# A change to a kernel

A Trainium2 kernel in raw Bass. Each change is traced through the code before it is run; then its result is given, and at the end why.

## The inputs

From the reference program:

~~~python
D_MODEL = 1024
BATCH = 1
SEQ = 512
DEPTH = 2
GRID_W = 64
CTX_LEN = 256
N_EVEN = (DEPTH + 1) // 2
N_ODD = DEPTH // 2
RNN_WIDTH = D_MODEL // 2
LRU_HEADS = 8
LRU_HEAD_DIM = RNN_WIDTH // LRU_HEADS
LRU_CONV = 4
LRU_C = 8.0
LRU_A_MIN = 0.9
LRU_A_MAX = 0.999
HYENA_WIDTH = D_MODEL // 2
HYENA_ORDER = 2
HYENA_SHORT_CONV = 3
FILTER_EMB = 33
FILTER_HIDDEN = 64
HYENA_DECAY_TARGET = 1e-2
HYENA_FAST_PCT = 0.3
HYENA_SLOW_PCT = 1.5
HYENA_SHIFT = 0.05
IN_WIDTH = 2 * RNN_WIDTH + (HYENA_ORDER + 1) * HYENA_WIDTH
CONF_KERNEL = 31
N_EXPERTS = 16
EC_CAPACITY = 2
EXPERT_FF = 1024
N_MOD = 6
EPS = 1e-6
DEPTH_2 = 1
N_MIXERS = 4
MIX_WIDTH = 256
HEAD_DIM = 64
N_HEADS = 4
NORM_EPS = 1e-6
NEG_INF = -1e30
GDN_CONV = 4
GDN_CHUNK = 64
SG_CHUNK = 128
SG_GROUPS = 4
SG_GROUP_DIM = MIX_WIDTH // SG_GROUPS
RWKV_DECAY_RANK = 64
RWKV_A_RANK = 64
RWKV_GN_EPS = 64e-5
RW_WIDTH = 3 * MIX_WIDTH + RWKV_DECAY_RANK + RWKV_A_RANK
NSA_KV_DIM = HEAD_DIM
NSA_CMP_LEN = 32
NSA_SEL_BLOCK = 64
def setup_inputs(seed=0):
    out = dict(first_inputs(seed))
    for name, value in second_inputs(seed + 1).items():
        if name != "x":
            out[name + "_2"] = value
    return out
def setup_inputs(seed=0):
    import zlib
    import numpy as np
    out = dict(_drawn_inputs(seed))
    spreads = {}
    factors = {'conv_a_b': 2.772,
     'lru_br': 51.932,
     'lru_bi': 27.395,
     'conv_b_b': 6.671,
     'filt_freq': 2.904,
     'cf_b1': 8.0,
     'cf_dw_b': 7.293,
     'cf_ln_b': 8.0,
     'cf_b2': 8.0,
     'sg_ln_gain_2': 4.685,
     'sg_ln_bias_2': 32.819,
     'sg_b_s_2': 3.004,
     'rw_w_up_2': 3.293,
     'rw_a0_2': 5.545,
     'rw_k_k_2': 136.26,
     'rw_k_a_2': 3.283,
     'rw_gn_bias_2': 8.0,
     'nsa_cmp_pos_2': 4.99,
     'gdn_norm_2': 2.736,
     'rw_gn_gain_2': 2.978}
    for name, (base, spread) in spreads.items():
        noise = np.random.default_rng([zlib.crc32(name.encode()), seed]).standard_normal(out[name].shape)
        drawn = base * np.exp(spread * noise) if base else spread * noise
        out[name] = jnp.asarray(drawn.astype(out[name].dtype))
    for name, factor in factors.items():
        out[name] = (out[name] * factor).astype(out[name].dtype)
    return out
~~~

## The kernel

This version passes the check below. Parts that the changes do not touch are left out, as marked.

~~~python
import itertools
import math
import numpy as np
import concourse.bass as bass
from concourse import mybir
F32 = mybir.dt.float32
ALU = mybir.AluOpType
ACT = mybir.ActivationFunctionType
AXX = mybir.AxisListType.X
P = 128
T = 512
D = 1024
# ... lines 13 to 26 left out
GRID_W = 64
# ... lines 28 to 31 left out
NCMP = T // 16 - 1
# ... lines 33 to 39 left out
QKV, GZ, SU, SV, SZ, RK, RZ, NQ, NKV, NZ, NPROJ = 0, 6, 8, 10, 12, 14, 21, 23, 25, 28, 30
# ... lines 41 to 108 left out
    rows = [p % 32 == 8 * i + 4 * (np.arange(P)[None, :] // 64) for i in range(4)]
# ... lines 110 to 136 left out
class Kernel:
# ... lines 138 to 157 left out
        self.bank = [nc.alloc_psum_tensor(f"bank{i}", [P, 512], F32) for i in range(8)]
# ... lines 159 to 164 left out
    def up(self, sem, name=None, step=1):
        s = self.sem(sem)
        self.count[sem] += step
        if name is not None:
            assert name not in self.counted, name
            self.counted[name] = (sem, self.count[sem])
        return s, step
    def at(self, name):
        sem, value = self.known[name] if self.known else ("vector", 1)
        return self.sem(sem), value
    def vec(self, ins, name=None):
        ins.then_inc(*self.up("vector", name))
        self.nc.vector.wait_ge(self.sems["vector"], self.count["vector"])
    def act(self, ins, name=None):
        ins.then_inc(*self.up("scalar", name))
        self.nc.scalar.wait_ge(self.sems["scalar"], self.count["scalar"])
    def mm(self, out, lhsT, rhs, start=True, stop=True):
        return self.nc.tensor.matmul(out, lhsT, rhs, start=start, stop=stop, skip_group_check=True)
    def turn(self, out, in_, n=P):
        return self.nc.tensor.transpose(out, in_, self.con("ident", 0, n, 0, n))
# ... lines 185 to 195 left out
    def blocks(self, name, i):
# ... lines 197 to 230 left out
def strips_tensor(k, name, c, kd, src, b):
# ... lines 232 to 234 left out
        ins = k.mm(k.bank[b][32 * g:32 * g + 32, 0:P], k.con("ones", 0, 32), src[:, g * P:(g + 1) * P], c == 0, c == kd - 1)
    ins.then_inc(*k.up("tensor", f"{name}.sum{c}"))
# ... lines 237 to 241 left out
def strips_vector(k, name, kd, b, i=0, eps=EPS):
    v, r = k.nc.vector, k.RT[:, i, :]
    v.wait_ge(*k.at(f"{name}.sum{kd - 1}"))
# ... lines 245 to 249 left out
    rows = k.RT[:, i, :] if rows is None else rows
# ... lines 251 to 264 left out
        k.vec(v.scalar_tensor_tensor(out=dst(c), in0=src(c), scalar=k.GA[:, slot, c:c + 1], in1=k.bank[b][:, :],
                                     op0=ALU.mult, op1=ALU.mult), f"{name}.scaled{c}")
# ... lines 267 to 273 left out
    for _ in stream:
# ... lines 275 to 285 left out
def project_steps(k, name, sources, free=(None, None)):
    p = k.nc.sync
    for i, src in enumerate(sources):
        last = f"{name}.mm{i - 2}" if i >= 2 else free[i]
        if last:
            p.wait_ge(*k.at(last))
# ... lines 292 to 381 left out
def pair_vector(k, f, name, i, gate, last, between=None):
# ... lines 383 to 414 left out
def dwconv_vector(k, dst, src, n, wname, w0, stride, ntap, lead, bname=None, b0=0, name=None):
    v, last = k.nc.vector, [j for j in range(ntap) if j != lead][-1]
# ... lines 417 to 421 left out
    for j in range(ntap):
        d = j - lead
        if d:
            lo, hi = max(0, -d), min(n, n - d)
# ... lines 426 to 441 left out
        k.vec(v.scalar_tensor_tensor(out=tmp3, in0=tmp3, scalar=1.0 / d, in1=tmp2, op0=ALU.add, op1=ALU.mult))
    k.vec(v.scalar_tensor_tensor(out=tmp, in0=tmp3, scalar=1.0, in1=tmp, op0=ALU.add, op1=ALU.mult))
    k.vec(v.tensor_scalar(x, x, 0.0, None, ALU.max))
    k.vec(v.scalar_tensor_tensor(out=x, in0=tmp, scalar=2.0, in1=x, op0=ALU.mult, op1=ALU.add), f"{name}.softplus")
# ... lines 446 to 452 left out
def adaln_sync(k, wm, lo, hi, free=()):
    p, slots = k.nc.sync, wm.shape[1]
    for n in range(lo, hi):
# ... lines 456 to 458 left out
        elif n - lo < len(free):
            p.wait_ge(*k.at(free[n - lo]))
        src = k.a["w_mod"][layer].rearrange("(k p) c -> k p c", p=P)[j % KD][:, (j // KD) * 2048:(j // KD + 1) * 2048]
        p.dma_start(wm[:, (n - lo) % slots, :], src).then_inc(*k.up(f"wm{lo}_{(n - lo) % slots}", f"ad.w{n}", 16))
# ... lines 463 to 479 left out
def turned_tensor(k, g, rows):
# ... lines 481 to 483 left out
        ins = k.turn(k.bank[4 + g % 2][:, j * P:(j + 1) * P], rows[:, j * P:(j + 1) * P])
    ins.then_inc(*k.up("tensor", f"ad.turned{g}"))
# ... lines 486 to 499 left out
def mods_vector(k, g):
    v, layer, i = k.nc.vector, g // 3, g % 3
    v.wait_ge(*k.at(f"ad.turned{g}"))
    turned = k.bank[4 + g % 2][:, :].rearrange("p (j q r) -> p q j r", q=4, r=32)
# ... lines 504 to 508 left out
    for _ in range(n):
# ... lines 510 to 514 left out
        self.both = at.sb("filt_both", [P, RW])
# ... lines 516 to 526 left out
        at = Place(k.nc, k.base)
# ... lines 528 to 575 left out
    for _ in range(count):
# ... lines 577 to 598 left out
    for c, _ in enumerate(rms_tensor(k, "rx", KD, T, 6)):
# ... lines 600 to 602 left out
    for j, _ in enumerate(bins_tensor(k, f, 0)):
# ... lines 604 to 607 left out
    for _ in taps_tensor(k, f, 1):
# ... lines 609 to 611 left out
    for _ in range(count):
        k.mm(k.bank[b][:, 0:NFIRST - 1], k.con("ones"), k.C[:, 0:NFIRST - 1])
def taps_tensor(k, f, o):
    t, bank = k.nc.tensor, k.bank
    for n in range(2):
# ... lines 617 to 623 left out
        cols = slice(n * P, (n + 1) * P)
# ... lines 625 to 631 left out
def bins_tensor(k, f, o):
    t, bank = k.nc.tensor, k.bank
    t.wait_ge(*k.at(f"sp.parts{o}.1"))
    for j in range(9):
# ... lines 636 to 638 left out
        if j < 8:
            part = f.parts[:, (0, 1, 2, 3)[j // 2], :, :]
# ... lines 641 to 657 left out
    k.vec(v.scalar_tensor_tensor(out=dst, in0=q, scalar=-c1, in1=dst, op0=ALU.mult, op1=ALU.add))
    k.vec(v.scalar_tensor_tensor(out=dst, in0=q, scalar=-(2 * math.pi - c1), in1=dst, op0=ALU.mult, op1=ALU.add))
    k.vec(v.tensor_scalar(dst, dst, 3.1415925, -3.1415925, ALU.min, ALU.max), name)
def opening_vector(k, m, f):
    v, bank, SPL = k.nc.vector, k.bank, k.SPL
# ... lines 663 to 699 left out
def mean_vector(k, name, kd, n, r, b):
    v = k.nc.vector
    v.wait_ge(*k.at(f"{name}.sum{kd - 1}"))
# ... lines 703 to 711 left out
    v, bank, q, parts = k.nc.vector, k.bank, f.q, f.parts
# ... lines 713 to 730 left out
    k.vec(k.nc.vector.scalar_tensor_tensor(out=dst, in0=src, scalar=k.GA[:, slot, c:c + 1], in1=r, op0=ALU.mult, op1=ALU.mult),
          f"{name}.scaled{c}")
def opening_scalar(k, m, f):
# ... lines 734 to 751 left out
    s.wait_ge(*k.at(f"rc.sum{KD - 1}"))
# ... lines 753 to 765 left out
def squares_scalar(k, name, src, chunks, n):
    s = k.nc.scalar
    for c in chunks:
        if c >= 2:
            s.wait_ge(*k.at(f"{name}.sum{c - 2}"))
# ... lines 771 to 783 left out
def block_sync(k, n):
    if n >= 2:
        k.nc.sync.wait_ge(*k.at(f"in{n - 2}.mm"))
    k.nc.sync.dma_start(k.W[:, n % 2, :, :], k.blocks("w_in", BLOCKS[n])).then_inc(*k.up(f"w{n % 2}", f"in{n}.w", 16))
def block_tensor(k, n, b, last=None):
    t = k.nc.tensor
    t.wait_ge(*k.at(f"in{n}.w"))
    if last:
        t.wait_ge(*k.at(last))
    for c in range(KD):
        ins = k.mm(k.bank[b][:, :], k.W[:, n % 2, c, :], k.H[:, c, :], c == 0, c == KD - 1)
# ... lines 795 to 801 left out
        ins = k.mm(k.bank[6][:, 0:TC], k.W[:, n % 2, c, :], m.xc[:, c, :], c == 0, c == KD - 1)
# ... lines 803 to 808 left out
def other_sync(k, m, u):
    p = k.nc.sync
    c, n, x, _, _ = unit_of(m, u)
# ... lines 812 to 816 left out
def unit_tensor(k, m, u):
    t, bank = k.nc.tensor, k.bank
    c, n, x, _, _ = unit_of(m, u)
# ... lines 820 to 831 left out
    s, bank = k.nc.scalar, k.bank
# ... lines 833 to 851 left out
    k.vec(v.scalar_tensor_tensor(out=s, in0=a, scalar=1.0, in1=s, op0=ALU.add, op1=ALU.mult))
    k.vec(v.scalar_tensor_tensor(out=h, in0=a, scalar=1.0, in1=h, op0=ALU.add, op1=ALU.mult))
# ... lines 854 to 870 left out
def hyena_turn_tensor(k, m, o):
    t, bank = k.nc.tensor, k.bank
# ... lines 873 to 882 left out
    ins.then_inc(*k.up("tensor", f"hy{o}.turned"))
def hyena_turn_scalar(k, m, o):
    k.nc.scalar.wait_ge(*k.at(f"hy{o}.turned"))
# ... lines 886 to 889 left out
    t, bank = k.nc.tensor, k.bank
# ... lines 891 to 901 left out
    v, bank, kf, sd = k.nc.vector, k.bank, m.kf, m.sd
# ... lines 903 to 915 left out
    t, bank = k.nc.tensor, k.bank
# ... lines 917 to 929 left out
    k.vec(v.scalar_tensor_tensor(out=front, in0=front, scalar=bias, in1=b[:, 0:TC], op0=ALU.mult, op1=ALU.add))
    k.vec(v.scalar_tensor_tensor(out=back, in0=back, scalar=bias, in1=b[:, 0:TC], op0=ALU.mult, op1=ALU.add))
# ... lines 932 to 936 left out
def out_sync(k, m, experts):
    p = k.nc.sync
    for i in range(KD):
# ... lines 940 to 954 left out
        p.dma_start(out_weights(k, m, i % 3), k.blocks("w_out", i)).then_inc(*k.up(f"wo{i % 3}", f"wo.w{i}", 16))
def out_half_tensor(k, m, i, q):
    for c in range(4 * q, 4 * q + 4):
        ins = k.mm(k.bank[4 + i % 4][:, :], out_weights(k, m, i % 3)[:, c, :], m.pr[:, 4 + c, :], c == 0, c == KD - 1)
# ... lines 959 to 984 left out
        k.vec(v.scalar_tensor_tensor(out=k.X[:, i, :], in0=k.bank[4 + i % 4][:, :], scalar=k.MOD[:, 0, 16 + i, 0:1],
                                     in1=k.X[:, i, :], op0=ALU.mult, op1=ALU.add), f"wo.out{i}")
# ... lines 987 to 992 left out
    rows = adaln_sync(k, m.filters.wm, KD, 2 * KD, [f"ad.row{n}" for n in (6, 7, 5)])
    for _ in range(3):
# ... lines 995 to 1004 left out
    rows = adaln_sync(k, m.wm, 2 * KD, NEARLY)
# ... lines 1006 to 1013 left out
        for _ in range(ROWS_WITH.get(n, 0)):
# ... lines 1015 to 1027 left out
    rows = adaln_tensor(k, m.wm, k.cs, 2 * KD, NEARLY, k.mrow)
# ... lines 1029 to 1061 left out
    rows = adaln_vector(k, 2 * KD, NEARLY)
# ... lines 1063 to 1125 left out
        L, at = f"_{layer}", Place(k.nc, k.base)
# ... lines 1127 to 1135 left out
        self.late, self.both = work[0:NE, 576:576 + CAP], work[0:NE, 640:640 + CAP]
# ... lines 1137 to 1141 left out
        self.pt, self.tok = k.R, k.mrow
# ... lines 1143 to 1162 left out
        up = [(i, q, e, j) for i in range(NPAIR) for e in range(2) for j in range(2) for q in (1, 3)]
# ... lines 1164 to 1185 left out
def experts_sync(k, m, early):
    p, last = k.nc.sync, len(m.order)
# ... lines 1188 to 1220 left out
def route_sums_tensor(k, m, c, squares):
# ... lines 1222 to 1230 left out
        ins = k.mm(b[:, P:P + NE], k.con("ones"), m.sh[:, :], False, True)
    ins.then_inc(*k.up("tensor", f"{m.name}.n.sum{c}"))
def route_tensor(k, m):
    t, bank, name = k.nc.tensor, k.bank, m.name
    t.wait_ge(*k.at(f"{name}.raw"))
    k.turn(bank[1][:, 0:P], m.raw[:, 0:P]).then_inc(*k.up("tensor", f"{name}.columns"))
# ... lines 1237 to 1241 left out
        ins = k.turn(bank[2][0:3 * NE, n * P:(n + 1) * P], flat[:, n * NE:(n + 3) * NE])
# ... lines 1243 to 1247 left out
    k.turn(bank[3][:, 0:NE], m.bars, NE).then_inc(*k.up("tensor", f"{name}.bars"))
# ... lines 1249 to 1266 left out
    s, bank, name = k.nc.scalar, k.bank, m.name
# ... lines 1268 to 1278 left out
def route_vector(k, m):
    v, bank, name, SM = k.nc.vector, k.bank, m.name, k.SM
    v.wait_ge(*k.at(f"{name}.n.sum{KD - 1}"))
# ... lines 1282 to 1334 left out
        ins = k.mm(b[:, 0:NE + 1], picked(m, i)[:, n, :, :].rearrange("p e c -> p (e c)"), m.told[:, n, :], n == 0, n == NT - 1)
# ... lines 1336 to 1344 left out
def give_vector(k, m, i):
    g = m.gate[:, i % 2, :]
    k.vec(k.nc.vector.tensor_scalar(m.pt[:, :], m.tok[:, :], g[:, 0:1], g[:, 1:2], ALU.is_equal, ALU.mult), f"{m.name}.pt{i}")
# ... lines 1348 to 1363 left out
def gather_tensor(k, m, i, h):
# ... lines 1365 to 1377 left out
    for c in range(4 * h, 4 * h + 4):
        dst = b[:, (c % 4) * P:(c % 4 + 1) * P]
        if fetched(i):
            ins = k.turn(dst, rows_of(m, i)[:, c * P:(c + 1) * P])
# ... lines 1382 to 1422 left out
def hidden_tensor(k, m, i, e):
    t, bank = k.nc.tensor, k.bank
    t.wait_ge(*k.at(f"{m.name}.hs{i}.{e}"))
    for c in range(4):
        ins = k.turn(bank[2 + e][:, c * P:(c + 1) * P], m.hs[:, e, c * P:(c + 1) * P])
    ins.then_inc(*k.up("tensor", f"{m.name}.hidden{i}.{e}"))
def hidden_scalar(k, m, i, e):
    k.nc.scalar.wait_ge(*k.at(f"{m.name}.hidden{i}.{e}"))
    k.act(k.nc.scalar.copy(m.hst[:, e, :, :], fm3(k.bank[2 + e][:, :], 4)), f"{m.name}.hst{i}.{e}")
def scatter_bank(k, i, c):
    return k.bank[4 + c % (4 if i == NPAIR - 1 else 2)]
def scatter_tensor(k, m, i, chunks=range(KD)):
    t, back = k.nc.tensor, 4 if i == NPAIR - 1 else 2
    t.wait_ge(*k.at(f"{m.name}.pt{i}"))
    for c in chunks:
# ... lines 1438 to 1440 left out
        k.mm(scatter_bank(k, i, c)[:, :], m.yy[:, c * P:(c + 1) * P], m.pt[:, :]).then_inc(
# ... lines 1442 to 1446 left out
        k.vec(v.scalar_tensor_tensor(out=k.X[:, c, :], in0=scatter_bank(k, i, c)[:, :], scalar=k.MOD[:, m.layer, 40 + c, 0:1],
                                     in1=k.X[:, c, :], op0=ALU.mult, op1=ALU.add), f"{m.name}.add{i}.{c}")
# ... lines 1449 to 1468 left out
def down_scalar(k, m, i, f):
    k.nc.scalar.wait_ge(*k.at(f"{m.name}.down{i}.{f}.1"))
    k.act(k.nc.scalar.copy(m.yy[:, 512 * f:512 * f + 512], k.bank[f][:, :]))
    for c in range(4 * f, 4 * f + 4):
        k.here_as(f"{m.name}.yy{i}.{c}", "scalar")
def down_part_scalar(k, m, i, f, g):
    o = 512 * f + 256 * g
    k.nc.scalar.wait_ge(*k.at(f"{m.name}.down{i}.{f}.1.{g}"))
    k.act(k.nc.scalar.copy(m.yy[:, o:o + 256], k.bank[1 + g][:, 0:256]))
# ... lines 1478 to 1480 left out
    t, bank = k.nc.tensor, k.bank
# ... lines 1482 to 1575 left out
        at = Place(k.nc, k.base)
        self.wm = at.sb("cf_wmod", [P, 8, 2048])
        low, at = at.then(), Place(k.nc, k.base + 14 * 8192)
# ... lines 1579 to 1585 left out
        self.rows = at.sb("cf_rows", [P, 512])
SEVEN = (1, 2, 3, 5, 6, 7)
EXPAND_BANKS = ((6, 7), (0, 1))
def expand_sync(k, m):
    for i in range(KD):
        if i >= 2:
            k.nc.sync.wait_ge(*k.at(f"c1.d{i - 2}"))
        for e in range(2):
            k.nc.sync.dma_start(m.fast.w[i % 2][:, e, :, :], k.blocks("cf_w1", i + KD * (1 - e))).then_inc(
# ... lines 1595 to 1633 left out
def expand_scalar(k, m):
    s, f, gs = k.nc.scalar, m.fast, m.gs
    for i in range(KD):
# ... lines 1637 to 1639 left out
        if i in SEVEN:
            k.act(s.copy(f.u[:, 1:3, :].rearrange("p e t -> p (e t)"), a[:, :]), f"c1.p{i}")
            s.wait_ge(*k.at(f"c1.b{i}"))
            k.act(s.copy(m.q[:, :], b[:, :]), f"c1.q{i}")
# ... lines 1644 to 1652 left out
def expand_vector(k, m):
    v, f, u, gs = k.nc.vector, m.fast, m.u, m.gs
    rows, half = T // GRID_W, (CF_K - 1) // 2
# ... lines 1656 to 1659 left out
    for i in range(KD):
# ... lines 1661 to 1675 left out
        k.vec(v.scalar_tensor_tensor(out=u[:, :], in0=m.v[:, :] if i in SEVEN else b[:, :], scalar=bias, in1=gs[:, :],
                                     op0=ALU.add, op1=ALU.mult), f"c1.mult{i}")
# ... lines 1678 to 1680 left out
        for d in range(-(rows - 1), rows):
            if d:
                lo, hi = max(0, -d * GRID_W), min(T, T - d * GRID_W)
                k.vec(v.scalar_tensor_tensor(out=y[:, lo:hi], in0=u[:, lo + d * GRID_W:hi + d * GRID_W], scalar=tap(d, i),
                                             in1=y[:, lo:hi], op0=ALU.mult, op1=ALU.add), f"cm.sq{i}" if d == rows - 1 else None)
def mixer1_sync(k, m, experts):
    rows = adaln_sync(k, m.wm, NEARLY, len(ROWS))
    for i, _ in enumerate(expand_sync(k, m)):
        for _ in range(2 if i < 4 else 0):
            next(rows)
    blocks = pairs_sync(k, m.fast, "c2", [k.blocks("cf_w2", c) for c in range(KD)], (f"c1.d{KD - 2}", f"c1.d{KD - 1}"))
    next(blocks)
    next(blocks)
# ... lines 1694 to 1696 left out
    for n in range(1, 5):
        k.nc.sync.wait_ge(*k.at(f"ad.row{NEARLY + KD + 2 * n - 1}"))
        unit_sync(k, experts, n)
        if n == 3:
            next(blocks)
    all_steps(blocks)
def mixer1_tensor(k, m, experts):
    t, bank = k.nc.tensor, k.bank
# ... lines 1705 to 1707 left out
    rows = adaln_tensor(k, m.wm, k.cs, NEARLY, len(ROWS), m.rows)
# ... lines 1709 to 1759 left out
def mixer1_vector(k, m, experts):
    v, bank = k.nc.vector, k.bank
# ... lines 1762 to 1765 left out
    v.wait_ge(*k.at(f"cm.sum{KD - 1}"))
# ... lines 1767 to 1790 left out
class Second:
    def __init__(self, k):
        at = Place(k.nc, k.base)
        self.pj = at.sb("proj2", [P, NPROJ, T])
        self.sl = at.sb("proj2_small", [96, T])
        self.ys = at.sb("mixer_out", [P, 8, T])
# ... lines 1797 to 1809 left out
        self.at, self.til, self.qt, self.aq, self.kh = (d.sb("delta_" + n, [P, 4, T]) for n in ("at", "til", "qt", "aq", "kh"))
        self.bv, self.aak, self.ark, self.vv, self.kv = (d.sb("delta_" + n, [P, 2, T]) for n in ("bv", "aak", "ark", "v", "kv"))
        self.lam = d.sb("delta_lam", [P, 4, NCH])
        self.z3, self.up = self.ys[:, 4, :], self.ys[:, 5, 0:256]
# ... lines 1814 to 1824 left out
        self.xc = n.sb("cmp_x", [P, 32, NCMP])
        self.hc = n.sb("cmp_h", [P, 32])
        self.sc = n.sb("scores", [P, 6, 512 + 384 + 32])
        self.pt = n.sb("scores_t", [P, 2, 8 * P])
# ... lines 1829 to 1831 left out
        self.mix = self.pj[:, 0:KD, :]
        self.wm = self.pj[:, 8:12, :].rearrange("p (s k) t -> p s (k t)", s=2).rearrange("p s (k c) -> p s k c", c=P)
        self.sg = self.pj[:, 12:20, :].rearrange("p (s q) t -> p s q t", s=2)
NPAIRS = NPROJ // 2
def fast_sync(k, m):
    p = k.nc.sync
    for i in range(NPAIRS):
        if i >= 2:
            p.wait_ge(*k.at(f"w2.d{i - 2}"))
        for e in range(2):
            p.dma_start(m.fw[:, i % 2, e, :, :], k.blocks("w_in_2", 2 * i + e)).then_inc(
# ... lines 1843 to 1879 left out
def fast_scalar(k, m):
    s, early = k.nc.scalar, early_scalar(k, m)
    s.wait_ge(*k.at("small.mm"))
    k.act(s.copy(m.sl[:, :], k.bank[6][0:96, :]), "small.raw")
    for i in range(1, NPAIRS):
# ... lines 1885 to 1888 left out
        k.act(s.copy(m.fu[:, 1 + i % 2, :], a[:, LOW]), f"w2.p{i}")
        next(early, None)
        s.wait_ge(*k.at(f"w2.c{i}"))
        k.act(s.copy(m.pj[:, 2 * i, LOW], a[:, LOW]), f"w2.c11.{i}")
# ... lines 1893 to 1901 left out
def fast_vector(k, m):
# ... lines 1903 to 1910 left out
    k.vec(v.tensor_copy(m.pj[:, 0, :], k.bank[0][:, :]), "w2.c11.0")
    small_vector(k, m)
    v.wait_ge(*k.at("w2.d0"))
    k.vec(v.tensor_copy(m.pj[:, 1, :], k.bank[1][:, :]), "w2.out0")
    for i in range(1, NPAIRS):
        a, b = k.bank[2 * (i % 2)], k.bank[2 * (i % 2) + 1]
        rows = m.pj[:, 2 * i:2 * i + 2, :].rearrange("p e t -> p (e t)")
# ... lines 1918 to 1930 left out
def early_vector(k, m):
    v, PJ, SL, SM = k.nc.vector, m.pj, m.sl, k.SM
# ... lines 1933 to 1955 left out
        k.vec(v.scalar_tensor_tensor(out=y, in0=lw, scalar=k.vector_of("rw_mu_2", c), in1=y, op0=ALU.mult, op1=ALU.add),
              f"rw.mixed{c}")
        if c % 2 or c == 6:
            yield
def early_scalar(k, m):
    s, PJ, SL, SM = k.nc.scalar, m.pj, m.sl, k.SM
# ... lines 1962 to 1983 left out
ORDER = [NPROJ + 8 * q + m for m in range(KD) for q in range(4)]
# ... lines 1985 to 1987 left out
class Gates:
    def __init__(self, k, m):
        PJ = m.pj
# ... lines 1991 to 1997 left out
def gates_sync(k, g):
    p = k.nc.sync
    for j in range(FAST):
        p.wait_ge(*k.at(f"gates.mm{j - 2}" if j >= 2 else "small.mm"))
        p.dma_start(k.W[:, j % 2, :, :], k.blocks("w_in_2", ORDER[j])).then_inc(*k.up(f"w{j % 2}", f"gates.w{j}", 16))
    for i in range(NFAST):
        p.wait_ge(*k.at(f"gates.d{i - 2}" if i >= 2 else f"gates.mm{FAST - 1}" if i else "inverse.vector"))
        for e in range(2):
            p.dma_start(g.w[i % 2][:, e, :, :], k.blocks("w_in_2", ORDER[FAST + 2 * i + e])).then_inc(
                *k.up(f"gates_w{i % 2}{e}", f"gates.pw{i}.{e}", 16))
    p.wait_ge(*k.at(f"gates.d{NFAST - 2}"))
    for j in range(LATE, len(ORDER)):
        p.dma_start(g.block(k, j), k.blocks("w_in_2", ORDER[j])).then_inc(*k.up(f"gates_w0{j % 2}", f"gates.w{j}", 16))
# ... lines 2011 to 2075 left out
def gate_pair_scalar(k, g, i):
# ... lines 2077 to 2084 left out
    k.act(s.copy(g.p, k.bank[3][:, LOW]), f"gates.p{i}")
# ... lines 2086 to 2177 left out
def head_strips_tensor(k, m, name, i, after, src, b, last):
    t = k.nc.tensor
    t.wait_ge(*k.at(after))
    for g in range(4):
        ins = k.mm(k.bank[b][32 * g:32 * g + 32, 0:P], m.heads[:, 32 * i:32 * i + 32], src[:, g * P:(g + 1) * P], i == 0, last)
    if last:
# ... lines 2184 to 2202 left out
def head_centre_vector(k, name, i, x, b):
    v = k.nc.vector
    v.wait_ge(*k.at(f"{name}.sum{i}"))
# ... lines 2206 to 2217 left out
def to_rows_tensor(k, name, b, src, dst=HALVES):
# ... lines 2219 to 2221 left out
    ins.then_inc(*k.up("tensor", f"{name}.turned"))
    yield
def to_rows_scalar(k, name, b, dst):
    yield
    k.nc.scalar.wait_ge(*k.at(f"{name}.turned"))
    k.act(k.nc.scalar.copy(dst, k.bank[b][:, :]), f"{name}.rows")
def squares_of(m):
    return m.kh[:, 0, :], m.kh[:, 1, :], m.bv[:, 0, :], m.bv[:, 1, :]
def gdn_prepare_tensor(k, m, filler):
    t, bank, PJ, SL = k.nc.tensor, k.bank, m.pj, m.sl
# ... lines 2232 to 2238 left out
    head_spread_tensor(k, m, "gp", 0, m.ys[:, 1, :], 1)
    head_spread_tensor(k, m, "gp", 1, m.ys[:, 1, :], 2)
    yield
    t.wait_ge(*k.at("gp.scaled1"))
    head_spread_tensor(k, m, "gp", 2, m.ys[:, 1, :], 1)
    head_spread_tensor(k, m, "gp", 3, m.ys[:, 1, :], 2)
    yield
    for p in range(2):
        q, key, val = PJ[:, p, :], PJ[:, 2 + p, :], PJ[:, 4 + p, :]
# ... lines 2248 to 2252 left out
        for _ in range(5 - 2 * p):
# ... lines 2254 to 2259 left out
        yield from to_rows_tensor(k, f"gp{p}.bv", 1, val, OTHERS)
# ... lines 2261 to 2263 left out
def gdn_prepare_scalar(k, m, filler):
    s, PJ, SL, SM = k.nc.scalar, m.pj, m.sl, k.SM
# ... lines 2266 to 2274 left out
    for p in range(2):
# ... lines 2276 to 2281 left out
        for _ in range(5 - 2 * p):
# ... lines 2283 to 2287 left out
def gdn_prepare_vector(k, m):
    v, bank, PJ, SL, SM = k.nc.vector, k.bank, m.pj, m.sl, k.SM
# ... lines 2290 to 2293 left out
    head_root_vector(k, m, "gp", m.rt[:, 0, :], m.ys[:, 1, :])
# ... lines 2295 to 2302 left out
    for p in range(2):
        q, key, val = PJ[:, p, :], PJ[:, 2 + p, :], PJ[:, 4 + p, :]
# ... lines 2305 to 2321 left out
        k.vec(v.tensor_tensor(val, val, BB, ALU.mult), f"gp{p}.bv")
# ... lines 2323 to 2332 left out
def gdn_finish_tensor(k, m):
    constants_tensor(k, 1, 6)
    head_strips_tensor(k, m, "gf", 0, "gf.sq0", m.sc[:, 0, 0:T], 0, False)
    head_strips_tensor(k, m, "gf", 1, "gf.sq1", m.sc[:, 1, 0:T], 0, True)
    yield
    yield
    head_spread_tensor(k, m, "gf", 0, m.sc[:, 2, 0:T], 0)
    yield
    k.nc.tensor.wait_ge(*k.at("gf.scaled0"))
    head_spread_tensor(k, m, "gf", 1, m.sc[:, 2, 0:T], 0)
    yield
def gdn_finish_scalar(k, m):
    for p in range(2):
        head_square_scalar(k, f"gf.sq{p}", "states.scalar", m.sc[:, p, 0:T], m.ys[:, p, :])
# ... lines 2347 to 2351 left out
def gdn_finish_vector(k, m):
# ... lines 2353 to 2355 left out
    head_root_vector(k, m, "gf", m.rt[:, 0, :], m.sc[:, 2, 0:T])
    yield
    for p in range(2):
        y = m.ys[:, p, :]
        head_scaled_vector(k, "gf", p, y, k.vector_of("gdn_norm_2"), 0)
        k.vec(v.tensor_tensor(y, y, m.pj[:, GZ + p, :], ALU.mult))
        yield
def rwkv_prepare_tensor(k, m):
    t, bank, PJ = k.nc.tensor, k.bank, m.pj
# ... lines 2365 to 2370 left out
    for p in range(2):
        r, key, val = PJ[:, RK + p, :], PJ[:, RK + 2 + p, :], PJ[:, RK + 4 + p, :]
# ... lines 2373 to 2376 left out
        head_spread_tensor(k, m, "rp", p, m.ys[:, 0, :], 6)
# ... lines 2378 to 2388 left out
        yield from to_rows_tensor(k, f"rp{p}.vv", 6, val)
# ... lines 2390 to 2397 left out
def rwkv_prepare_scalar(k, m):
    s, bank, PJ = k.nc.scalar, k.bank, m.pj
# ... lines 2400 to 2425 left out
def rwkv_prepare_vector(k, m):
    v, bank, PJ = k.nc.vector, k.bank, m.pj
# ... lines 2428 to 2430 left out
    head_root_vector(k, m, "rp", m.rt[:, 1, :], m.ys[:, 0, :])
    for p in range(2):
        r, key, val = PJ[:, RK + p, :], PJ[:, RK + 2 + p, :], PJ[:, RK + 4 + p, :]
# ... lines 2434 to 2448 left out
        k.vec(v.tensor_tensor(m.ys[:, 6 + p, :], bank[4][:, :], val, ALU.mult))
# ... lines 2450 to 2463 left out
        v.wait_ge(*k.at(f"rp{p}.vv.turned"))
# ... lines 2465 to 2478 left out
def rwkv_finish_tensor(k, m):
    for p in range(2):
        yield from head_sums_tensor(k, f"rf.sum{p}", f"rf.centred{p - 1}" if p else "states.scalar", m.ys[:, 4 + p, :], 4)
    k.nc.tensor.wait_ge(*k.at("rf.centred1"))
    for p in range(2):
        head_strips_tensor(k, m, "rf", p, f"rf.sq{p}", m.pj[:, 12 + p, :], 4, p == 1)
    yield
    yield
    head_spread_tensor(k, m, "rf", 0, m.pj[:, 14, :], 4)
    yield
    k.nc.tensor.wait_ge(*k.at("rf.scaled0"))
    head_spread_tensor(k, m, "rf", 1, m.pj[:, 14, :], 4)
    yield
def rwkv_finish_scalar(k, m):
    for p in range(2):
        head_square_scalar(k, f"rf.sq{p}", f"rf.centred{p}", m.pj[:, 12 + p, :], m.ys[:, 4 + p, :])
# ... lines 2495 to 2500 left out
def rwkv_finish_vector(k, m):
    v = k.nc.vector
    for p in range(2):
        head_centre_vector(k, "rf", p, m.ys[:, 4 + p, :], 4)
# ... lines 2505 to 2507 left out
    head_root_vector(k, m, "rf", m.rt[:, 1, :], m.pj[:, 14, :])
    yield
    for p in range(2):
        y = m.ys[:, 4 + p, :]
        head_scaled_vector(k, "rf", p, y, k.vector_of("rw_gn_gain_2", p), 4)
        k.vec(v.scalar_tensor_tensor(out=y, in0=y, scalar=k.vector_of("rw_gn_bias_2", p), in1=m.ys[:, 6 + p, :],
                                     op0=ALU.add, op1=ALU.add))
        k.vec(v.tensor_tensor(y, y, m.pj[:, RZ + p, :], ALU.mult))
        yield
OTHERS = HALVES[::-1]
class Deltas:
    def __init__(self, k, m):
        PJ = m.pj
# ... lines 2521 to 2524 left out
def products_tensor(k, *products):
    last = {}
    for n in range(NCH):
        c = slice(n * CH, (n + 1) * CH)
        for name, b, left, right, change in products:
            for r, o in zip(HALVES, OTHERS if change else HALVES):
                last[name] = k.mm(k.bank[b][o, c], left[r, c], right[r, c])
            if n == NCH - 1:
                last[name].then_inc(*k.up("tensor", name))
# ... lines 2534 to 2540 left out
def levels_tensor(k, m, d):
    t = k.nc.tensor
    for p in range(4):
# ... lines 2544 to 2550 left out
        ins.then_inc(*k.up("tensor", f"lv0.turned{p}"))
# ... lines 2552 to 2571 left out
def levels_scalar(k, m, d):
    s = k.nc.scalar
    for lv in range(1, LEVELS):
        for p in range(4):
            s.wait_ge(*k.at(f"lv{lv}.m{p}"))
            k.act(s.copy(d.mm[:, p, :], k.bank[p][:, :]), f"lv{lv}.mm{p}")
def levels_vector(k, m, d):
# ... lines 2579 to 2582 left out
    for p in range(4):
        v.wait_ge(*k.at(f"lv0.turned{p}"))
# ... lines 2585 to 2638 left out
def chunks_scalar(k, m, d, filler):
    s = k.nc.scalar
    for n in range(NCH):
        c, ob = slice(n * CH, (n + 1) * CH), k.bank[(2, 4)[n % 2]]
        for _ in range(3):
            next(filler, None)
        s.wait_ge(*k.at(f"ch.o{n}"))
        for p, y in enumerate((0, 1, 4, 5)):
            k.act(s.copy(m.ys[:, y, c], ob[:, p * CH:(p + 1) * CH]), f"ch.y{n}" if p == 3 else None)
# ... lines 2648 to 2670 left out
def spatial_tensor(k, m, filler):
    t, bank, PJ = k.nc.tensor, k.bank, m.pj
    squares = (m.tmp, k.R)
    for c in range(2):
        all_steps(head_sums_tensor(k, f"sp.sum{c}", "sp.gelu", PJ[:, SV + c, :], c))
# ... lines 2676 to 2681 left out
    for c in range(2):
        head_spread_tensor(k, m, "sp", c, m.ys[:, 0, :], c)
        next(filler, None)
    t.wait_ge(*k.at("sp1"))
    for n in range(NT):
        if n >= 2:
            t.wait_ge(*k.at(f"sp.v{n - 2}"))
        for c in range(2):
            ins = k.turn(bank[1 + n % 2][:, c * P:(c + 1) * P], PJ[:, SV + c, n * P:(n + 1) * P])
        ins.then_inc(*k.up("tensor", f"sp.turned{n}"))
# ... lines 2692 to 2695 left out
    for c in range(2):
        for j, r in enumerate(HALVES):
            k.mm(fm3(bank[4 + c][r, :], NT), k.con("ones", 0, 64, 0, 1),
                 m.bs[:, 2 * c + j, :].unsqueeze(1).broadcast_to([1, NT, P]), True, False)
        for n in range(NT):
            for j, r in enumerate(HALVES):
# ... lines 2702 to 2706 left out
def spatial_scalar(k, m, filler):
    s, a, PJ = k.nc.scalar, k.a, m.pj
# ... lines 2709 to 2715 left out
    for _ in range(5):
# ... lines 2717 to 2720 left out
    for z in (RZ, NZ):
        k.act(s.activation(PJ[:, z:z + 2, :], PJ[:, z:z + 2, :], ACT.Silu), "sp.silu" if z == NZ else None)
# ... lines 2723 to 2725 left out
def spatial_vector(k, m):
    v, bank, PJ = k.nc.vector, k.bank, m.pj
# ... lines 2728 to 2732 left out
    head_root_vector(k, m, "sp", m.rt[:, 0, :], m.ys[:, 0, :])
    for c in range(2):
        head_scaled_vector(k, "sp", c, PJ[:, SV + c, :], k.vector_of("sg_ln_gain_2", c), c)
    for n in range(NT):
        v.wait_ge(*k.at(f"sp.turned{n}"))
        k.vec(v.tensor_copy(m.vt[:, n, :], bank[1 + n % 2][:, 0:256]), f"sp.v{n}")
    v.wait_ge(*k.at("sp.silu"))
    for c in range(2):
        y = m.ys[:, 2 + c, :]
# ... lines 2742 to 2745 left out
UNITS = [(n // 2, n % 2, 2 * (n % 3)) for n in range(2 * NT)]
FIRST = ((0, 2), (1, 5))
NBANKS = (1, 2, 5, 6)
def keys_tensor(k, m):
    t, bank, PJ = k.nc.tensor, k.bank, m.pj
    yield
    t.wait_ge(*k.at("ky.sigmoid"))
    for n in range(NT):
        b = bank[NBANKS[n]]
        for q in range(2):
            k.turn(b[:, q * P:(q + 1) * P], PJ[:, NKV + 1 + q, n * P:(n + 1) * P])
        ins = k.turn(b[:, 256:352], m.sl[:, n * P:(n + 1) * P], 96)
    ins.then_inc(*k.up("tensor", "ky.turned"))
# ... lines 2759 to 2764 left out
    for j in range(32):
        for r in HALVES:
            ins = k.mm(bank[1][r, 0:NCMP], m.cw[r, j, :], m.xc[r, j, :], j == 0, j == 31)
# ... lines 2768 to 2771 left out
    for r in HALVES:
        k.mm(bank[2][r, 0:NCMP], m.cw2[0:64, :], m.hc[0:64, 0:NCMP])
    k.mm(bank[5][0:NCMP, 0:HD], m.hc[64:128, 0:NCMP], m.cw2[64:128, :]).then_inc(*k.up("tensor", "ky.compressed"))
    yield
def keys_scalar(k, m):
# ... lines 2777 to 2784 left out
    k.act(s.activation(m.hc[:, 0:NCMP], k.bank[1][:, 0:NCMP], ACT.Gelu_apprx_tanh), "ky.gelu")
    yield
    yield
def keys_vector(k, m):
    v, bank, PJ = k.nc.vector, k.bank, m.pj
# ... lines 2790 to 2793 left out
    for c in range(2):
        for e, r in enumerate(HALVES):
# ... lines 2796 to 2798 left out
    v.wait_ge(*k.at("ky.turned"))
# ... lines 2800 to 2808 left out
    for h in range(2):
        src = KC[:, 16 * h:16 * h + 16 * NCMP].rearrange("p (n j) -> p j n", j=16)
        k.vec(v.tensor_tensor(m.xc[:, 16 * h:16 * h + 16, :], src,
                              m.cp[:, 16 * h:16 * h + 16].unsqueeze(2).broadcast_to([P, 16, NCMP]), ALU.add), "ky.x" if h else None)
# ... lines 2813 to 2817 left out
    k.vec(v.tensor_copy(m.kc[:, 0:NCMP], bank[2][:, 0:NCMP]))
    k.vec(v.tensor_copy(m.vc[0:NCMP, :], bank[5][0:NCMP, 0:HD]))
def blocks_of(m, c):
    n1, n2 = c + 1, min(c + 1, 3)
    b = [(j * P, P, m.vs[:, j, 0, :]) for j in range(n1)]
    b += [(512 + j * P, P, m.vs[:, c + 1 - n2 + j, 1, :]) for j in range(n2)]
    return n1, n2, b + [(896, NCMP, m.vc[0:NCMP, :])]
def spans_of(c):
    return (0, (c + 1) * P), (512, 512 + min(c + 1, 3) * P), (896, 896 + NCMP)
def score_banks(k, n, e):
    if n < 2:
        return k.bank[FIRST[n][e]], k.bank[FIRST[n][e]], P
    return k.bank[2 * e], k.bank[2 * e + 1], 0
def scores_tensor(k, m, n):
    t, bank = k.nc.tensor, k.bank
    c, hp, _ = UNITS[n]
    n1, n2, _ = blocks_of(m, c)
    q = m.pj[:, NQ + hp, c * P:(c + 1) * P]
    if n >= 2:
        t.wait_ge(*k.at(f"at{n - 1}.biased1.2"))
    if n == 2:
        for j in range(LATE, len(ORDER)):
            t.wait_ge(*k.at(f"gates.open{j}"))
    for e, r in enumerate(HALVES):
        k.mm(score_banks(k, n, e)[0][:, 0:n1 * P], q[r, :], m.ks[r, 0:n1 * P])
    for e, r in enumerate(HALVES):
        _, b, o = score_banks(k, n, e)
        k.mm(b[:, o:o + n2 * P], q[r, :], m.kw[r, (c + 1 - n2) * P:(c + 1) * P], o == 0)
# ... lines 2846 to 2871 stand in the diff
    scores_tensor(k, m, 0)
    scores_tensor(k, m, 1)
    for _ in range(4):
        next(filler, None)
    turned_weights_tensor(k, m, 0)
    all_steps(filler)
    scores_tensor(k, m, 2)
    mixed_tensor(k, m, 0)
    for n in range(1, last + 1):
        turned_weights_tensor(k, m, n)
        if n + 2 <= last:
            scores_tensor(k, m, n + 2)
        elif n + 1 == last:
            t.wait_ge(*k.at("mg.w0"))
            t.wait_ge(*k.at(f"at{last}.biased1.2"))
            branch_tensor(k, m, 0, 0)
            branch_tensor(k, m, 0, 1)
        else:
            branch_tensor(k, m, 0, 2)
        mixed_tensor(k, m, n)
def biased_vector(k, m, n):
    v, bank = k.nc.vector, k.bank
    c, hp, u = UNITS[n]
    (_, n1), (_, n2), _ = spans_of(c)
# ... lines 2896 to 2898 left out
    for e in range(2):
        (b0, b1, o), sc, ms = score_banks(k, n, e), m.sc[:, u + e, :], m.ms[:, u + e, :]
        slope = SLOPES[2 * hp + e]
        for b, dst, ps, far in ((0, sc[:, 0:n1], b0[:, 0:n1], k.con("dist", 384 - P * c, n1)),
                                (1, sc[:, 512:512 + n2], b1[:, o:o + n2], k.con("distw", 384 - n2, n2)),
                                (2, sc[:, 896:896 + NCMP], b1[:, 384:384 + NCMP], cd[:, c, 0:NCMP])):
            k.vec(v.tensor_tensor_reduce(out=dst, in0=ps, in1=far, scale=slope, scalar=3e38, op0=ALU.add, op1=ALU.min,
                                         accum_out=ms[:, b:b + 1]), f"at{n}.biased{e}.{b}")
def weights_vector(k, m, n):
    v = k.nc.vector
    c, hp, u = UNITS[n]
    tot = m.ms[:, u:u + 2, 3:6]
    v.wait_ge(*k.at(f"at{n}.exp"))
    k.vec(v.reciprocal(tot, tot))
    k.vec(v.tensor_tensor(tot, tot, m.gt[:, c, 6 * hp:6 * hp + 6].rearrange("p (h b) -> p h b", b=3), ALU.mult))
    for b, (lo, hi) in enumerate(spans_of(c)):
        if hi - lo <= P:
            x = m.sc[:, u:u + 2, lo:hi]
            k.vec(v.tensor_tensor(x, x, tot[:, :, b:b + 1].broadcast_to([P, 2, hi - lo]), ALU.mult),
                  f"at{n}.weights" if b == 2 else None)
        else:
            for e in range(2):
                x = m.sc[:, u + e, lo:hi]
                k.vec(v.tensor_scalar(x, x, m.ms[:, u + e, 3 + b:4 + b], None, ALU.mult))
def out_heads_vector(k, m, n):
    v = k.nc.vector
# ... lines 2925 to 2931 stand in the diff
    biased_vector(k, m, 1)
    weights_vector(k, m, 0)
    all_steps(filler)
    for n in range(last + 1):
        if n + 1 <= last:
            weights_vector(k, m, n + 1)
        if n + 2 <= last:
            biased_vector(k, m, n + 2)
        out_heads_vector(k, m, n)
def exponentials_scalar(k, m, n):
    s = k.nc.scalar
    c, hp, u = UNITS[n]
    for e in range(2):
        for b, (lo, hi) in enumerate(spans_of(c)):
            x = m.sc[:, u + e, lo:hi]
            s.wait_ge(*k.at(f"at{n}.biased{e}.{b}"))
            k.act(s.activation(x, x, ACT.Exp, scale=-1.0, bias=m.ms[:, u + e, b:b + 1], accum_out=m.ms[:, u + e, 3 + b:4 + b]),
# ... lines 2949 to 2963 stand in the diff
    for _ in range(4):
        next(filler, None)
    turned_weights_scalar(k, m, 0)
    all_steps(filler)
    for n in range(1, len(UNITS)):
        if n + 1 < len(UNITS):
            exponentials_scalar(k, m, n + 1)
        turned_weights_scalar(k, m, n)
def merge_sync(k, m):
    p = k.nc.sync
    for j in range(len(ORDER) - 2, len(ORDER)):
        p.wait_ge(*k.at(f"gates.stored{j}"))
    for c in range(KD):
        if c >= 2:
            p.wait_ge(*k.at(f"mg.y{c - 2}.3"))
        p.dma_start(m.wm[:, c % 2, :, :], k.blocks("w_branch", c)).then_inc(*k.up(f"merge_w{c % 2}", f"mg.w{c}", 16))
        if c >= 2:
            p.wait_ge(*k.at(f"mg.out{c - 2}"))
        p.dma_start(m.sg[:, c % 2, :, :], k.a["gates"][4 * c:4 * c + 4].rearrange("q p t -> p q t")).then_inc(
            *k.up(f"merge_g{c % 2}", f"mg.g{c}", 16))
def branch_tensor(k, m, c, q):
    for i in range(2):
        ins = k.mm(k.bank[4 * (c % 2) + q][:, :], m.wm[:, c % 2, 2 * q + i, :], m.ys[:, 2 * q + i, :], i == 0, i == 1)
# ... lines 2987 to 3009 left out
def second_sync(k, m):
# ... lines 3011 to 3016 left out
    last = f"gates.mm{len(ORDER) - 1}"
    all_steps(pairs_sync(k, m.fast, "w3", [k.blocks("w_out_2", i) for i in range(KD)], (last, last)))
# ... lines 3019 to 3093 left out
def two_sums_tensor(k, e, c):
# ... lines 3095 to 3098 left out
    ins.then_inc(*k.up("tensor", f"n1.sum{c}"))
def two_norms_vector(k):
    v, bank, r = k.nc.vector, k.bank, k.RT[:, 0, :]
    v.wait_ge(*k.at(f"n1.sum{KD - 1}"))
# ... lines 3103 to 3119 left out
def second_vector(k, m):
# ... lines 3121 to 3131 left out
    for _ in range(4 * EARLY):
# ... lines 3133 to 3200 left out
def arrange(inp):
# ... lines 3202 to 3237 left out
    cols = np.r_[0:768, 776:3592, 3604:7956]
    f["w_in_2"] = weight_blocks(w2[:, cols])
# ... lines 3240 to 3250 left out
def program(make, shapes):
    known, nc = {}, None
    for _ in range(2):
# ... lines 3254 to 3271 left out
~~~

## The check

Each version is built for the chip and then run in the instruction-level simulator with its race detector on. The run must end, and the outputs must be finite and agree with the reference within bounds. A version can fail by a data race, a semaphore race, a deadlock, NaN or inf, wrong values, a read of memory that it has not written, or a refusal by the build. The simulator fills memory that was never written with NaN and refuses most reads of bytes that still belong to an earlier tile.

## Change 1, to the kernel above

~~~diff
--- before.py
+++ after.py
@@ -2846,26 +2846,35 @@
     for e, r in enumerate(HALVES):
         ins = k.mm(score_banks(k, n, e)[1][:, 384:384 + NCMP], q[r, :], m.kc[r, 0:NCMP], n >= 2)
     ins.then_inc(*k.up("tensor", f"at{n}.scores"))
+def parts_of(m, n):
+    last = len(blocks_of(m, UNITS[n][0])[2]) - 1
+    return [(e, o, min(o + 4, last + 1), o == last) for e in range(2) for o in range(0, last + 1, 4)]
+def part_number(m, n, i):
+    return sum(len(parts_of(m, x)) for x in range(n)) + i
 def turned_weights_tensor(k, m, n):
-    t, bank = k.nc.tensor, k.bank
-    c, hp, u = UNITS[n]
+    t, (c, hp, u) = k.nc.tensor, UNITS[n]
+    blocks = blocks_of(m, c)[2]
     t.wait_ge(*k.at(f"at{n}.weights"))
-    for e in range(2):
-        for j, (o, w, _) in enumerate(blocks_of(m, c)[2]):
-            if n and e == 1 and j == 4:
-                t.wait_ge(*k.at(f"at{n - 1}.out"))
-            ins = k.turn(bank[4 + 2 * e + j // 4][0:w, (j % 4) * P:(j % 4 + 1) * P], m.sc[:, u + e, o:o + w])
-        ins.then_inc(*k.up("tensor", f"at{n}.turned{e}"))
+    for i, (e, lo, hi, _) in enumerate(parts_of(m, n)):
+        x = part_number(m, n, i)
+        if x >= 3:
+            t.wait_ge(*k.at(f"at.part{x - 3}"))
+        for j in range(lo, hi):
+            o, w, _ = blocks[j]
+            ins = k.turn(k.bank[4 + x % 3][0:w, (j - lo) * P:(j - lo + 1) * P], m.sc[:, u + e, o:o + w])
+        ins.then_inc(*k.up("tensor", f"at.turned{x}"))
+def mixed_bank(k):
+    return k.bank[7][:, 0:P]
 def mixed_tensor(k, m, n):
-    t, bank = k.nc.tensor, k.bank
+    t = k.nc.tensor
     c, hp, u = UNITS[n]
     blocks = blocks_of(m, c)[2]
-    t.wait_ge(*k.at(f"at{n}.pt1"))
+    t.wait_ge(*k.at(f"at.part{part_number(m, n + 1, 0) - 1}"))
     if n:
         t.wait_ge(*k.at(f"at{n - 1}.out"))
     for j, (o, w, val) in enumerate(blocks):
         for e, r in enumerate(HALVES):
-            ins = k.mm(bank[7][r, 0:P], val, m.pt[0:w, e, j * P:(j + 1) * P], j == 0, j == len(blocks) - 1)
+            ins = k.mm(mixed_bank(k)[r, :], val, m.pt[0:w, e, j * P:(j + 1) * P], j == 0, j == len(blocks) - 1)
     ins.then_inc(*k.up("tensor", f"at{n}.mixed"))
 def attention_tensor(k, m, filler):
     t, last = k.nc.tensor, len(UNITS) - 1
@@ -2925,7 +2934,7 @@
     c, hp, u = UNITS[n]
     cols = slice(c * P, (c + 1) * P)
     v.wait_ge(*k.at(f"at{n}.mixed"))
-    k.vec(v.tensor_tensor(m.ys[:, 6 + hp, cols], k.bank[7][:, 0:P], m.pj[:, NZ + hp, cols], ALU.mult), f"at{n}.out")
+    k.vec(v.tensor_tensor(m.ys[:, 6 + hp, cols], mixed_bank(k), m.pj[:, NZ + hp, cols], ALU.mult), f"at{n}.out")
 def attention_vector(k, m, filler):
     last = len(UNITS) - 1
     biased_vector(k, m, 0)
@@ -2949,15 +2958,11 @@
                   f"at{n}.exp" if e and b == 2 else None)
 def turned_weights_scalar(k, m, n):
     s = k.nc.scalar
-    c, hp, u = UNITS[n]
-    j = len(blocks_of(m, c)[2]) - 1
-    for e in range(2):
-        bb, pt = (k.bank[4 + 2 * e], k.bank[5 + 2 * e]), m.pt[:, e, :]
-        s.wait_ge(*k.at(f"at{n}.turned{e}"))
-        for o in range(0, j, 4):
-            w = min(4, j - o)
-            k.act(s.copy(pt[:, o * P:(o + w) * P], bb[o // 4][:, 0:w * P]))
-        k.act(s.copy(pt[0:NCMP, j * P:(j + 1) * P], bb[j // 4][0:NCMP, (j % 4) * P:(j % 4 + 1) * P]), f"at{n}.pt{e}")
+    for i, (e, lo, hi, alone) in enumerate(parts_of(m, n)):
+        x = part_number(m, n, i)
+        rows = NCMP if alone else P
+        s.wait_ge(*k.at(f"at.turned{x}"))
+        k.act(s.copy(m.pt[0:rows, e, lo * P:hi * P], k.bank[4 + x % 3][0:rows, 0:(hi - lo) * P]), f"at.part{x}")
 def attention_scalar(k, m, filler):
     exponentials_scalar(k, m, 0)
     exponentials_scalar(k, m, 1)
~~~

### Trace

1. Hunks in order.
 - `parts_of`, `part_number`: new helpers that cut each unit's blocks into parts of at most four, numbered x globally.
 - `turned_weights_tensor`: transposes go to `k.bank[4 + x % 3]` (banks 4, 5, 6) with a wait on `at.part{x - 3}` and increments named `at.turned{x}`. The wait on `at{n - 1}.out` is gone.
 - `mixed_tensor`: uses `mixed_bank` (bank 7, columns 0:128) and waits on the unit's last `at.part`.
 - `out_heads_vector`: reads `mixed_bank(k)`, the same bytes as before.
 - `turned_weights_scalar`: one copy per part into `m.pt`, with 31 rows if the compressed block is alone and 128 otherwise.

2. Part counts. NCMP = 512 // 16 - 1 = 31, and blocks number n1 + n2 + 1.
 - Units 0, 1 (c=0): 3 blocks, parts (0,3) per head, so x = 0,1 and 2,3.
 - Units 2, 3 (c=1): 5 blocks, parts (0,4) and (4,5, alone), so x = 4..7 and 8..11.
 - Units 4, 5 (c=2): 7 blocks, parts (0,4),(4,7), so x = 12..19.
 - Units 6, 7 (c=3): 8 blocks, parts (0,4),(4,8), so x = 20..27.
 - `part_number(m, 8, 0) - 1` is 27 for the last mixed wait, and it never indexes `UNITS[8]`. Each name is counted once, so `assert name not in self.counted` holds. A part is at most 512 fp32 columns, exactly one 2 KiB bank.

3. Does x = 1 strike bank 5 while unit 1's scores are in it? `FIRST = ((0, 2), (1, 5))` puts unit 1, head 1 in bank 5, and the old unit 0 used banks 4 and 6, so this overlap is new. The tensor queue issues `scores_tensor(k, m, 1)`, then `turned_weights_tensor(k, m, 0)`, which waits on `at0.weights`. On the vector queue that name comes from `weights_vector(k, m, 0)`, issued after `biased_vector(k, m, 1)`, and `vec` makes the queue wait for each instruction's own count. All three reads of bank 5 by unit 1 are therefore complete before the transpose starts. The order is real.

4. The filler between. `all_steps(filler)` runs on the tensor queue after x = 0, 1 and could use a bank while the scalar copy reads it. The bank choice of the gates is left out; the printed line shows `k.bank[3][:, LOW]`, and the rest is not to be guessed. No printed line uses bank 5 there.

5. Bank reuse. x = 2 uses bank 6. x = 3 uses bank 4 again, after `at.part0`, the scalar copy of bank 4. In the middle, x = 7 takes bank 5, last used by x = 4 (4 + 4 % 3 = 5), and waits on `at.part4`. The last, x = 27, takes bank 4, as x = 24 did, and waits on `at.part24`. Each wait names precisely the last reader of its bank, so no transpose writes a bank × quadrant that the scalar engine still reads.

6. Removed wait on `at{n - 1}.out`. It guarded bank 7, where the old e = 1, j >= 4 blocks landed. Transposes no longer reach bank 7. The only writer now is `mixed_tensor`, which keeps `if n: t.wait_ge(*k.at(f"at{n - 1}.out"))`, so the vector read of the previous unit is covered.

7. Can the copy overwrite `m.pt` while the previous unit's mixed matmuls read it? There is one `m.pt` for all units. The tensor queue runs `mixed_tensor(n-1)` before `turned_weights_tensor(n)`, and each scalar copy waits on `at.turned{x}`, carried by a transpose of unit n. The Trainium skill's TensorE page states that MATMULs start and complete in program order, a transpose being one, so that increment implies the mixed reads have ended.

8. New stale read. For x = 0, `alone` is False, so the copy reads 128 rows of columns 0:384, while the compressed block's transpose wrote only rows 0:31 of columns 256:384. Could rows 31:127 be unwritten? In the spatial code, `k.mm(fm3(bank[4 + c][r, :], NT), ...)` over both halves fills all of banks 4 and 5 with finite sums, before any attention. Bank 6 had been written in full as `k.bank[4 + i % 4][:, :]` in the first block's output projection. PSUM is one set of banks allocated once, with no tile to release. Unit 1's scores in bank 5 do not touch columns 256:384. Earlier tensor writes precede the copy through the tensor semaphore.

9. Do those stale rows enter a result? `mixed_tensor` reads `m.pt[0:w, e, ...]` with w = NCMP for the compressed block, so rows 31:127 stay unread there. When c grows and that column range becomes a full block, its part copies 128 fresh rows first: unit 2's x = 4 writes j = 0..3. For x = 5 (alone), bank 6 is read on rows 0:31, columns 0:128, which the transpose wrote.

10. Values. The source `m.sc[:, u + e, o:o + w]` and destination `(j - lo) * P` match the copy `lo * P:hi * P`, so block j lands at column j*P of `m.pt`, where the matmul reads it. j = 7 ends at 1024 = 8*P, the tile's width. The copy's operands are PSUM to SBUF on ScalarE with 128 or 31 partitions from 0, which is legal.

11. Deadlock. The tensor queue now blocks inside `turned_weights_tensor(n)` for a scalar copy of the same unit: x = 7 needs part 4. The scalar queue first runs `exponentials_scalar(3)`, which needs `at3.biased*`, which needs scores 3; those were issued at loop n = 1, before turned 2. Vector's biased 3 follows weights 2, which needs exp 2, already done by scalar before its turned 1. For n = 7, x = 27 needs part 24 with no exponentials ahead. Nothing points back to the blocked instruction.

12. Score slots. `biased_vector(n+2)` rewrites the `m.sc` slot of unit n-1. It follows `out_heads_vector(n-1)` on the vector queue, which waits for `at{n-1}.mixed`, issued after unit n-1's transposes. The three-slot rotation remains guarded.

13. After attention. `branch_tensor` for c = 0 uses banks 0 to 2 in the printed calls, disjoint from 4 to 7. For c = 1 it reuses banks 4 to 7. `mixed_tensor(7)` waited on `at.part27`, and scalar copies wait in queue order, so banks 4 to 6 are drained; the wait for bank 7 stands in lines left out.

14. Weighing. Every new write and read has a closing line. The riskiest new access is the x = 1 transpose into bank 5, closed by `t.wait_ge(*k.at(f"at{n}.weights"))`, since weights 0 follow biased 1 on the vector queue. The residue is the gates filler's unseen banks. The forecast is that the version will pass.

Verdict before the run: it passes the check (chance of passing: 87 in 100).

### Result

The version passed the check. It also gave the right result on a Trainium2 chip.

## Why change 1 passed

A near version failed with a data race:

~~~text
PsumBankConflict: PSUM bank conflict (core 0): PE WRITE(bank7) and the earlier DVE READ(bank7) both use PSUM bank 7, partitions 0-31, and nothing orders them: the earlier instruction is DVE instruction #1604 and engine PE is only synchronized with DVE instructions through #1603.
Prior Instruction I-3987 : DVE TensorTensor wait:S[tensor]>=942 out=[dt.float32@mixer_out_119_set+3072:[[4096, 128], [1, 128]]] in=[dt.float32@bank7_set:[[512, 128], [1, 128]], dt.float32@proj2_117_set+14336:[[15360, 128], [1, 128]]] op=AluOpType.mult  update:S[vector]++1
[cut]
~~~

From that version to this one:

~~~diff
--- before.py
+++ after.py
@@ -2864,6 +2864,6 @@
             ins = k.turn(k.bank[4 + x % 3][0:w, (j - lo) * P:(j - lo + 1) * P], m.sc[:, u + e, o:o + w])
         ins.then_inc(*k.up("tensor", f"at.turned{x}"))
-def mixed_bank(k, n):
-    return k.bank[7][:, (n % 2) * P:(n % 2 + 1) * P]
+def mixed_bank(k):
+    return k.bank[7][:, 0:P]
 def mixed_tensor(k, m, n):
     t = k.nc.tensor
@@ -2871,9 +2871,9 @@
     blocks = blocks_of(m, c)[2]
     t.wait_ge(*k.at(f"at.part{part_number(m, n + 1, 0) - 1}"))
-    if n >= 2:
-        t.wait_ge(*k.at(f"at{n - 2}.out"))
+    if n:
+        t.wait_ge(*k.at(f"at{n - 1}.out"))
     for j, (o, w, val) in enumerate(blocks):
         for e, r in enumerate(HALVES):
-            ins = k.mm(mixed_bank(k, n)[r, :], val, m.pt[0:w, e, j * P:(j + 1) * P], j == 0, j == len(blocks) - 1)
+            ins = k.mm(mixed_bank(k)[r, :], val, m.pt[0:w, e, j * P:(j + 1) * P], j == 0, j == len(blocks) - 1)
     ins.then_inc(*k.up("tensor", f"at{n}.mixed"))
 def attention_tensor(k, m, filler):
@@ -2935,5 +2935,5 @@
     cols = slice(c * P, (c + 1) * P)
     v.wait_ge(*k.at(f"at{n}.mixed"))
-    k.vec(v.tensor_tensor(m.ys[:, 6 + hp, cols], mixed_bank(k, n), m.pj[:, NZ + hp, cols], ALU.mult), f"at{n}.out")
+    k.vec(v.tensor_tensor(m.ys[:, 6 + hp, cols], mixed_bank(k), m.pj[:, NZ + hp, cols], ALU.mult), f"at{n}.out")
 def attention_vector(k, m, filler):
     last = len(UNITS) - 1
~~~

The change could most easily have broken at bank 7. The vector engine reads unit n-1's result there while TensorE goes on to unit n, and `turned_weights_tensor` lost its wait on `at{n - 1}.out`. The line that keeps it right is in `mixed_tensor`: `if n: t.wait_ge(*k.at(f"at{n - 1}.out"))`.

The near version alternated two column ranges of bank 7 and waited only for `if n >= 2`, on `at{n - 2}.out`. The message's DVE read writes `mixer_out` at 3072 = 6*512 and reads `proj2` at 14336 = 28*512 (NZ = 28), so it is unit 0's `at0.out`. The PE write is therefore very likely unit 1's mixed matmul, which had no `out` wait at all. "Synchronized through #1603" fits too: `scores_tensor(3)`, just ahead of it, waits on `at2.biased1.2`, the vector instruction issued directly before `at0.out`, #1604.

The deciding rule is in the Trainium skill's PSUM page and in the message: two engines conflict by bank and 32-partition quadrant, even at disjoint columns. By that page the near version could raise PSUM_COLLISION on a chip if the two accesses met in time; that is not run. The passing version ran correctly on one.

The trace in hindsight. Step 6 decided it: it listed the removed wait, and found the wait on `at{n - 1}.out` kept in `mixed_tensor`.

One statement there is false: "The only writer now is `mixed_tensor`". `branch_tensor` writes `k.bank[4 * (c % 2) + q]`, which is bank 7 for odd c and q = 3, as step 13 itself implies; `attention_tensor` calls it only for c = 0. Step 13 also places the printed c = 0 calls after attention; they stand inside `attention_tensor`, ahead of the mixed matmuls of units 6 and 7, which does not change the banks.

The part numbers 0 to 27, the banks, the `m.pt` order and the deadlock walk recount correctly.

Step 4 (the gates filler's banks), step 8 (spatial code before attention) and step 13 (bank 7's wait) rest on left-out lines. The pass settles for the simulator that none of them breaks; the right chip result supports it.

To carry over. When a change moves PSUM results between banks or drops a wait, check for each TensorE write that the other engine's last read anywhere in that bank and quadrant is waited for. Separate columns of one bank do not separate the engines.
